# A change to a kernel

A Trainium2 kernel in raw Bass. Each change is traced through the code before it is run; then its result is given, and at the end why.

## The inputs

From the reference program:

~~~python
D_MODEL = 1024
BATCH = 1
SEQ = 128
DEPTH = 2
DEC_BATCH = 1
DEC_SEQ = 256
PAST_LEN = 128
GRID_W = 64
MIX_W = 512
HG_HEADS = 4
HG_DK = 128
HG_DV = MIX_W // HG_HEADS
HG_CHUNK = 16
ML_HEADS = 4
ML_DK = 128
ML_DV = MIX_W // ML_HEADS
ML_CHUNK = 64
MB_HEADS = 8
MB_HEADDIM = MIX_W // MB_HEADS
MB_DINNER = MIX_W
MB_GROUPS = 2
MB_DSTATE = 64
MB_CONV = 3
MB_XBC = MB_DINNER + 2 * MB_GROUPS * MB_DSTATE
MB_CHUNK = 64
D_FF = 2816
N_BRANCH = 3
N_MOD = 9
ALPHA = (2 * DEPTH) ** 0.25
BETA = (8 * DEPTH) ** -0.25
LN_EPS = 1e-5
RMS_EPS = 1e-6
IN_SIZES = (HG_HEADS * HG_DK, HG_HEADS * HG_DV, HG_HEADS * HG_DV, 2 * HG_HEADS * HG_DK,
            ML_HEADS * ML_DK, ML_HEADS * ML_DK, ML_HEADS * ML_DV, ML_HEADS * ML_DV, 2 * ML_HEADS, 2 * ML_HEADS,
            MB_DINNER, MB_XBC, 2 * MB_HEADS, N_BRANCH * D_MODEL)
D_IN = sum(IN_SIZES)
kernel_name = 'hybrid_diffusion_prefix_trunk'
~~~

The reference program's inputs, by name, type and shape:

~~~text
x_prompt: float32 [1, 128, 1024]
x_sample: float32 [1, 256, 1024]
state_hgrn: float32 [1, 2, 2, 4, 128, 128]
state_mlstm_C: float32 [1, 2, 2, 4, 128, 128]
state_mlstm_n: float32 [1, 2, 2, 4, 128]
state_mlstm_m: float32 [1, 2, 2, 4]
state_ssd: float32 [1, 2, 2, 8, 64, 64]
c: float32 [1, 1024]
c_ctx: float32 [1024]
w_mod: float32 [2, 1024, 9216]
b_mod: float32 [2, 9216]
ln_g: float32 [2, 3, 1024]
ln_b: float32 [2, 3, 1024]
ffn_w_gu: float32 [2, 2, 1024, 5632]
ffn_w_down: float32 [2, 2, 2816, 1024]
w_in: float32 [2, 1024, 8992]
hg_lb: float32 [2, 2, 512]
hg_norm_g: float32 [2, 512]
ml_gate_b: float32 [2, 2, 2, 4]
ml_norm_g: float32 [2, 512]
mb_conv_w: float32 [2, 3, 768]
mb_conv_b: float32 [2, 768]
mb_dt_bias: float32 [2, 2, 8]
mb_a_log: float32 [2, 2, 8]
mb_d: float32 [2, 8]
mb_norm_g: float32 [2, 512]
w_branch: float32 [2, 3, 512, 1024]
w_out: float32 [2, 1024, 1024]
~~~

## The kernel

This version passes the check below. Parts that the changes do not touch are left out, as marked.

~~~python
import math
from contextlib import ExitStack
import numpy as np
import concourse.bass as bass
from concourse import mybir
F32 = mybir.dt.float32
F32R = mybir.dt.float32r
U8 = mybir.dt.uint8
ALU = mybir.AluOpType
ACT = mybir.ActivationFunctionType
AX = mybir.AxisListType
P = 128
D = 1024
L = 2
NC_TOK, NL_TOK = 128, 256
T = NC_TOK + NL_TOK
NT = T // P
# ... lines 18 to 21 left out
NH = MIX // P
# ... lines 23 to 31 left out
KTHIRDS = -(-NF // KC)
# ... lines 33 to 35 left out
TM = ("hi", "hg", "mv", "mo", "mz")
def parts_of(name, first, end):
    return [(name, b, m) for b in range(first, end) for m in range(4 if name in TM else 1)]
def mods(b):
    return [("mod", b, m) for m in range(4)]
def weave(firsts, mods):
    seq, firsts = [], list(firsts)
    for n, b in enumerate(mods):
        k = len(firsts) // (len(mods) - n)
        mine, firsts = firsts[:k], firsts[k:]
        lead, last = mine[:-1], mine[-1:]
# ... lines 47 to 52 left out
def sequence(l):
    first = parts_of("gu", 0, 4)
    gap, rest = mods(0), weave(parts_of("gu", 4, U_GU), range(1, 6))
    hg, n0, nm, si, sp, n2 = (((7,), (8, 9)), (10,), (11,), (12,), (13, 14, 15), (16,)) if l < L - 1 else (
        ((7,), ()), (8,), (9,), (10,), (11, 12), ())
    return {
        "f1": (first + gap if l == 0 else gap[:3] + first + gap[3:]) + rest[:1] + [("turn", 0, 0)] + rest[1:],
        "hd": mods(6)[:3] + parts_of("gr", 0, 2) + parts_of("hf", 0, 2) + mods(6)[3:]
        + parts_of("hf", 2, 3) + [("turn", 6, 0)] + parts_of("hf", 3, 8) + parts_of("hq", 0, 4)
        + parts_of("hi", 0, 1) + parts_of("hg", 0, 1),
        "hg": weave(parts_of("mv", 0, 1) + parts_of("mo", 0, 1), hg[0]) + weave(
            parts_of("mq", 0, 4) + parts_of("mk", 0, 1), hg[1]) + parts_of("mk", 1, 4),
        "n0": parts_of("bg", 0, 1) + weave(parts_of("bg", 1, 2), n0),
        "ml": [(n, b, 0) for n, b in (("xbc", 0), ("bg", 2), ("xbc", 1), ("bg", 3), ("xbc", 2), ("bg", 4),
                                      ("xbc", 3), ("bg", 5), ("xbc", 4), ("xbc", 5))],
        "nm": weave(parts_of("mz", 0, 1), nm),
        "si": weave(parts_of("bg", 6, 12), si),
        "sp": weave(parts_of("bg", 12, 21), sp),
        "n2": weave(parts_of("bg", 21, 24), n2),
# ... lines 72 to 78 stand in the diff
U_BR, U_OUT = 12, KC
MIXER = [phase for phase in SEQ[0] if phase not in ("f1", "f2")]
U_IN = [sum(p[0] != "turn" for phase in MIXER for p in s[phase]) for s in SEQ]
U_MIX = [n + U_BR + U_OUT for n in U_IN]
U_F2 = U_FFN + 4
U_SPLIT = [U_F1 + n + U_F2 for n in U_MIX]
# ... lines 85 to 89 left out
assert U_SPLIT[0] % NSET == 0 and PER % NSET == 0
MOD_ORDER = (2, 3, 4, 5, 6, 7, 8, 0, 1)
LOW0 = UW * 5 // 16
PAR, _n = {}, 0
for _name, _w in (("bmod", 72), ("ln", 48), ("normg", 12), ("convw", 18), ("convb", 6), ("row", 4),
                  ("mbd", 8)):
    PAR[_name] = _n
# ... lines 97 to 113 stand in the diff
        end = {"at": (nc.sbuf_base + 31) // 32 * 32}
        def at(name, shape, offset, dt=F32):
            size = int(np.prod(shape[1:])) * (1 if dt == U8 else 4)
            return nc.alloc_sbuf_tensor_at(name, shape, dt, offset=offset), offset + (size + 31) // 32 * 32
        def sb(name, shape, dt=F32):
            t, end["at"] = at(name, shape, end["at"], dt)
# ... lines 120 to 130 left out
        hmask = sb("hmask", [P, 2, len(LEVELS), P // 2], U8)
# ... lines 132 to 167 left out
        (pos, hmask_in), _ = region(arena, ("pos", [P, KC, NL_TOK]), ("hmask_in", [P, 2, len(LEVELS), P // 2]))
        (t_1, t_2, t_3, t_4, x_5, wb), g0 = region(
            arena, *[(f"t_{i}", [P, NT, P]) for i in (1, 2, 3, 4)], ("x_5", [P, T]), ("wb", [P, P]))
        (gates_a, y_hg, nyn0, nyn1, nsm), mix0 = region(
            g0, ("gates_a", [P, 24 - GB, T]), ("y_hg", [P, NH, T]), ("nyn0", [P, NH, P]), ("nyn1", [P, NH, P]),
# ... lines 173 to 180 left out
        assert max(e1, e2) <= g0 + (24 - GB) * T * 4
        (q, v, kk, fd, att, hs, kT0, kT1, qa, hgate), e3 = region(
            mix0, ("q", [P, NH, T]), ("v", [P, NT, MIX]), ("kk", [P, 2, NH, T]), ("fd", [P, 2, NH, T]),
            ("att", [P, NT, NH, P]), ("hs", [P, 2, NH, P]), ("kT0", [P, NH, P]), ("kT1", [P, NH, P]),
            ("qa", [P, 2, NH, T]), ("hgate", [P, NT, MIX]))
        kT = (kT0, kT1)
        sil = [att[:, n, :, :].rearrange("p a b -> p (a b)") for n in range(2)]
        so = [qa[:, d, :, 0:P] for d in range(2)]
# ... lines 189 to 201 left out
        assert e6 <= mz0 + 6144
        cbuf = (cbuf0, cbuf1)
        (xt, bt, yx, xw0, xw1, xw2), e5 = region(
            es, ("xt", [P, NT, MIX]), ("bt", [P, NT, P]), ("yx", [P, 2, MIX]), ("xw0", [P, MIX]), ("xw1", [P, MIX]),
            ("xw2", [P, MIX]))
        xw = (xw0, xw1, xw2)
        assert e5 <= xs0
        y_mb, e7 = at("y_mb", [P, NH, T], mz0 + 6144)
        (y_hi, y_lo, zt0, zt1), e8 = region(
# ... lines 211 to 216 stand in the diff
        ps = [banks8[:, i, :] for i in range(8)]
        def sem(name):
            return ctx.enter_context(nc.semaphore(name))
        raw_loaded = [sem(f"raw_loaded{i}") for i in range(NSET)]
        w_hi = sem("w_hi")
# ... lines 222 to 232 left out
        def signal(owner, name):
            made_ = sem(name)
            per_layer.append((made_, name))
            return made_
        def passed(signal_):
            return now["l"] * next(TOTAL.get(n, 0) for s_, n in per_layer if s_ is signal_)
# ... lines 239 to 241 left out
        gate_t = signal("act", "gate_t")
        gated = signal("dve", "gated")
        act_done = signal("dve", "act_done")
        resid = signal("dve", "resid")
        ln_sq = signal("act", "ln_sq")
        ln_s = signal("dve", "ln_s")
        ln_mean = signal("dve", "ln_mean")
        ln_rs = signal("dve", "ln_rs")
        ln_bc = signal("pe", "ln_bc")
        ln_x = signal("act", "ln_x")
        ln_var = signal("dve", "ln_var")
        ln_acc = signal("pe", "ln_acc")
        ln_std = signal("act", "ln_std")
        ln_out = signal("dve", "ln_out")
        md_go = signal("dve", "md_go")
        md_t = signal("act", "md_t")
        md_hi = signal("act", "md_hi")
        md_lo = signal("dve", "md_lo")
        evac = signal("act", "evac")
        post = signal("dve", "post")
        hg_u = signal("dve", "hg_u")
        hg_m = signal("pe", "hg_m")
        hg_c = signal("dve", "hg_c")
        hg_t = signal("pe", "hg_t")
        hg_k = signal("dve", "hg_k")
        hg_p = signal("pe", "hg_p")
        hg_i = signal("pe", "hg_i")
        hg_s = signal("dve", "hg_s")
        nm_sq = signal("act", "nm_sq")
        nm_ms = signal("dve", "nm_ms")
# ... lines 272 to 307 left out
        def width(l, k):
            for first in (UD1, plans[l].UD2):
                if first <= k < first + U_DOWN and (k - first) % KTHIRDS == KTHIRDS - 1:
                    return DOWN_LAST
            return UW
        class Steps:
# ... lines 314 to 319 left out
            def done(self):
                self.eng.wait_ge(self.sem, self.off + self.n)
        UF1, UD1, UM = 0, U_GU + U_MOD1, U_F1
        BANKS = {"gu": (0, 1, 2, 3), "gr": (0, 1), "hf": (2, 3, 0, 1), "hq": (2, 3, 0, 1), "mq": (1, 0), "mk": (1, 0), "xbc": (0, 0, 0, 0, 0, 1)}
        WIDE = {"hi": (4, 5, 6), "hg": (7, 2, 3), "mv": (1, 2, 3), "mo": (1, 2, 3), "mz": (6, 4, 0)}
        GATE_BANKS = {"n0": (0, 1), "ml": (1,), "si": (0, 1), "sp": (1, 3), "n2": (0, 1, 5)}
        MOD_BANK = {"f2": 6, "f1": 4, "hg": 0, "n0": 7, "nm": 1, "si": 4, "sp": 7, "n2": 7}
        TURN_BANKS = ((4, 5, 6), (2, 3, 2), (2, 3, 2))
        OUT_BANKS = (4, 5, 0, 1, 0, 1, 0, 1)
        COST = {"fm": 42, "tm": 42, "mod": 10, "turn": 5}
        def kind_of(name):
            return "tm" if name in TM else name if name in ("mod", "turn") else "fm"
        def banks_of(phase, name, b):
# ... lines 333 to 336 left out
            if name in ("mod", "turn"):
                return (2 if phase == "hg" and b in (8, 9) else MOD_BANK[phase],)
            two = GATE_BANKS[phase] if name == "bg" else BANKS[name]
            return (two[b % len(two)],)
        class Plan:
# ... lines 342 to 404 left out
            def slots(self):
                self.FILL, self.LATE, self.XBC = {}, {}, {}
                for phase, weights in SLOTS.items():
                    here = self.parts[phase]
                    total, done = sum(COST[it[0]] for it, _, _ in here), 0
                    limits = [sum(weights[:i + 1]) / sum(weights) for i in range(len(weights))]
                    fill = [[] for _ in weights]
                    for it, m, ends in here:
                        slot = next(i for i, v in enumerate(limits) if done / total < v - 1e-9)
                        fill[slot].append((it, m, ends))
                        done += COST[it[0]]
                    for i, mine in enumerate(fill):
                        ended = [it for it, _, ends in mine if ends]
                        first = [n for n, it in enumerate(ended) if it[1][0] == "xbc"]
# ... lines 419 to 449 left out
        def _(sp):
            for dst, src in ((cond, ins["cond"]), (lb_in, ins["hg_lb"]), (bmod0, ins["bmod0"]),
                             (pick, ins["pick"])):
                sp.dma_start(dst[tuple(slice(None) for _ in dst.shape)], src).then_inc(cond_loaded, 16)
# ... lines 454 to 457 left out
            for l in range(L):
                enter(l)
                def stream(first, count, src):
                    def unit(i, k):
                        w = width(l, k)
                        sp.wait_ge(w_used, glob(l, i(1) + (k + 1)))
                        sp.dma_start(raw[in_set(k)][:, 0:w],
                                     src(i(1) + (k - first))[:, 0:w]).then_inc(raw_loaded[in_set(k)], 16)
# ... lines 466 to 495 left out
        def _(pe):
            mm = nc.tensor.matmul
# ... lines 498 to 539 left out
            def sums(j):
                pe.wait_ge(ln_s, (KC - 1) * (j + 1) + passed(ln_s))
                column(2, tb0, True)
                column(3, tb1, True)
            def broadcast(bank, at_):
# ... lines 545 to 547 left out
                last.then_inc(ln_bc, 1)
            def layer_norm(l, j):
# ... lines 550 to 559 left out
                column(2, x[:, KC - 1, :], False).then_inc(ln_acc, 1)
                pe.wait_ge(ln_sq, KC * (j + 1) + passed(ln_sq))
                column(3, sq[(KC - 1) % 2], False).then_inc(ln_acc, 1)
                pe.wait_ge(ln_mean, j + 1 + passed(ln_mean))
                broadcast(4, 0)
                gap(1)
                pe.wait_ge(ln_rs, j + 1 + passed(ln_rs))
                broadcast(5, 9)
                gap(2)
            def ffn(l, j, u0):
                pe.wait_ge(gated, NF * j + 2 + passed(gated))
                first_units(l, u0, 2 * KC * j)
                def gate_up(i, k, m):
                    unit_split(pe, l, i(1) + k)
                    if m % 2 == 0:
                        pe.wait_ge(gated, i(2) + (NF * j + m // 2 + 1) + passed(gated))
# ... lines 576 to 591 left out
                first = (UD1, my().UD2)[j]
                def down(i, k):
                    b, third = (k - first) // KTHIRDS, (k - first) % KTHIRDS
                    unit_split(pe, l, i(1) + k)
                    pe.wait_ge(act_done, NF * j + min(NF, KC * (third + 1)) + passed(act_done))
                    if third == 0:
                        pe.wait_ge(gated, NF * (j + 1) + 2 + passed(gated))
# ... lines 599 to 602 left out
                each_unit(pe, first, U_DOWN - 1, down)
                sums(2 * j)
                down(lambda n: 0, first + U_DOWN - 1)
            def project(l, item, part):
# ... lines 607 to 628 left out
                for c2 in range(2):
                    c = 2 * part + c2
                    for t in range(NT):
# ... lines 632 to 634 left out
                        mm(out, xh, wh, start=(c == 0), stop=False)
                        mm(out, xl, wh, start=False, stop=False)
                        last = mm(out, xh, wl, start=False, stop=(c == KC - 1))
                last.then_inc(w_used, 1)
            def fill(l, phase, slot):
                for item, part, _ in my().FILL[phase, slot]:
                    project(l, item, part)
# ... lines 642 to 645 left out
            def normed(l, b, phase):
                if b == 0:
                    keys_turned(0)
                    keys_turned(1)
                    fill(l, phase, 0)
                    keys_turned(2)
                    pe.wait_ge(tr_act, 7 + passed(tr_act))
                for t in range(NT):
                    n = b * NT + t
                    fill(l, phase, t + (b == 0))
# ... lines 656 to 662 left out
            def hgrn(l):
                cols = lambda t: slice(t * P, (t + 1) * P)
                fill(l, "hg", 0)
                pe.wait_ge(evac, my().first_evac["hg", 0] + NT + passed(evac))
                pe.wait_ge(hg_u, 1 + passed(hg_u))
                for t in range(NT):
                    for g in range(NH):
# ... lines 670 to 685 stand in the diff
                    d, t = HG_STATES[i]
                    if i >= 2:
                        pe.wait_ge(hg_k, i - 1 + passed(hg_k))
                    for g in range(NH):
                        last = nc.tensor.transpose(ps[2 + i % 2][:, g * P:(g + 1) * P], kk[:, d, g, cols(t)],
                                                   ident[:, :])
                    last.then_inc(hg_t, 1)
                def state(i):
                    d, t = HG_STATES[i]
                    pe.wait_ge(hg_k, i + 1 + passed(hg_k))
                    if i:
                        pe.wait_ge(hg_s, i + passed(hg_s))
                    for g in range(NH):
                        last = mm(ps[7][:, g * P:(g + 1) * P], kT[i % 2][:, g, :], v[:, t, g * P:(g + 1) * P],
                                  start=True, stop=True)
                    last.then_inc(hg_p, 1)
                def inter(d, t):
                    for g in range(NH):
# ... lines 704 to 711 stand in the diff
                for t in range(NT):
                    for g in range(NH):
                        mm(ps[4 + t][:, g * P:(g + 1) * P], att[:, t, g, :], v[:, t, g * P:(g + 1) * P],
                           start=(g == 0), stop=True, skip_group_check=True)
                pe.wait_ge(st_loaded, 16 + passed(st_loaded))
                inter(0, 1)
                inter(1, 2).then_inc(hg_i, 1)
                fill(l, "hg", len(SLOTS["hg"]) - 3)
                state(0)
                turned_keys(2)
                fill(l, "hg", len(SLOTS["hg"]) - 2)
                state(1)
                turned_keys(3)
                fill(l, "hg", len(SLOTS["hg"]) - 1)
# ... lines 726 to 729 left out
            def rows():
# ... lines 731 to 733 left out
                for i, xi in enumerate((x_1, x_2, x_3, x_4)):
# ... lines 735 to 741 left out
                mm(ps[0][:, 0:P], mean_w[:, :], dlast[:, :], start=True, stop=True).then_inc(row_p, 1)
# ... lines 743 to 751 left out
            def spread(r, rr, bank, read):
                if read > 0:
                    pe.wait_ge(pr_x, read + passed(pr_x))
                mm(ps[bank][:, 0:T], ident[:, rr:rr + 1].to_broadcast([P, P]), x_5[:, :], start=True,
                   stop=True).then_inc(pr_bc, 1)
            def mlstm(l):
                def head(h):
                    for t in range(NT):
                        c = slice(t * P, (t + 1) * P)
                        last = mm(ps[3][:, c], mk[:, h, c], mq[:, h, c], start=True, stop=True)
# ... lines 762 to 764 left out
                def second(r):
# ... lines 766 to 768 left out
                    mm(ps[6 + r % 2][:, C1:2 * C1], mq[:, h, t2 * P:(t2 + 1) * P], cs[:, d, h, :], start=True,
# ... lines 770 to 774 left out
                for r in range(8):
# ... lines 776 to 778 left out
                    fill(l, "ml", r)
# ... lines 780 to 786 left out
                    for t in range(NT):
                        last = mm(ps[4 + r % 2][:, t * C1:(t + 1) * C1], st[r % 2][:, t * P:(t + 1) * P],
# ... lines 789 to 801 left out
            def ssd(l):
                pe.wait_ge(post, POST_CV + 6 + passed(post))
# ... lines 804 to 817 left out
                def state(d, t, weighed, freed):
# ... lines 819 to 821 left out
                    mm(ps[3][:, :], bt[:, t, :], xw[d][:, :], start=True, stop=True).then_inc(sd_p, 1)
# ... lines 823 to 929 left out
            for l in range(L):
# ... lines 931 to 938 left out
                pe.wait_ge(hg_s, 4 + passed(hg_s))
# ... lines 940 to 954 left out
        def _(act):
            af = nc.scalar.activation
            step = Steps(act, act_step)
            def round_unit(turn_, s, w=UW):
                act.wait_ge(raw_loaded[s], (turn_ + 1) * 16)
                act.copy(whi[s][:, 0:w], raw[s][:, 0:w]).then_inc(w_hi, 1)
# ... lines 961 to 966 left out
            for dst, src in ((x, ins["x"]), (pos, ins["pos"]), (hmask_in, ins["hmask"]), (ident, ins["ident"]),
                             (mean_w, ins["mean_w"]), (neg, ins["neg"]), (keep, ins["keep"]), (sgn, ins["sgn"]),
                             *((pars[l], ins["par"][l]) for l in range(L))):
                act.dma_start(dst[tuple(slice(None) for _ in dst.shape)], src).then_inc(start_loads, 16)
# ... lines 971 to 976 left out
            def first_row(g):
# ... lines 978 to 980 left out
                act.copy(modrows[g % 2][0:4, :], ps[g % 2][0:4, :]).then_inc(rows0_out, 1)
# ... lines 982 to 987 left out
            def modulated(j, n, scale, bias):
# ... lines 989 to 995 left out
                act.copy(h_hi[:, n, :], ht[n % 2][:, :]).then_inc(md_hi, 1)
            def squared(j, n):
                act.wait_ge(resid, 2 + KC * j + n + 1 + passed(resid))
                if n >= 2:
                    act.wait_ge(ln_s, (KC - 1) * j + n - 1 + passed(ln_s))
                af(sq[n % 2][:, :], x[:, n, :], ACT.Square).then_inc(ln_sq, 1)
            def layer_norm(l, j):
# ... lines 1003 to 1009 left out
                af(std[:, 6:9], std[:, 6:9], ACT.Sqrt, scale=ALPHA ** 2, bias=eps[:, 0:1]).then_inc(ln_std, 1)
# ... lines 1011 to 1013 left out
                for n in range(KC):
                    act.wait_ge(ln_out, KC * j + n + 1 + passed(ln_out))
# ... lines 1016 to 1026 left out
            def ffn(l, j, u0):
                def gate_up(i, k, m, gate):
# ... lines 1029 to 1031 left out
                    if m % 2:
                        unit_done(act, l, i(1) + gate)
                        act.wait_ge(gated, i(2) + (m // 2 + NF * j + 1) + passed(gated))
                        af(tb[jj][:, :], ps[2 * jj][:, 0:T], ACT.Tanh, scale=0.5).then_inc(gate_t, 1)
# ... lines 1036 to 1058 left out
                for b in range(KC):
                    first = (UD1, my().UD2)[j] + KTHIRDS * b
                    for k in range(KTHIRDS):
                        ahead(l, first + k)
# ... lines 1063 to 1068 left out
                else:
                    unit_done(act, l, units[-1])
                    if kind == "mod" and what[1] + passed(turned):
                        act.wait_ge(turned, what[1] + passed(turned))
                for n in range(len(banks)):
                    body(n, ps[banks[n]]).then_inc(evac, 1)
            def conv_out(b, bank):
                act.wait_ge(sd_w, b + 1 + passed(sd_w))
                af(bank[:, 0:T], cbuf[b % 2][:, :], ACT.Tanh).then_inc(cv_t, 1)
            def fill_out(l, phase, slot, led=()):
                if slot:
                    late_out(l, phase, slot - 1)
                for item, part, ends in my().FILL[phase, slot]:
                    if item[0] != "turn" and item[2][part] not in led:
                        ahead(l, item[2][part] - 1)
                    if ends and item not in my().LATE[phase, slot]:
                        gate_out(l, item)
            def late_out(l, phase, slot):
                for item in my().LATE[phase, slot]:
                    gate_out(l, item)
            def held_out(l, phase):
                late_out(l, phase, len(SLOTS[phase]) - 1)
            def tmp_free(buf_user):
                if buf_user > 0:
                    act.wait_ge(post, buf_user + passed(post))
            def normed(l, b, src, groups, width, phase):
                lnp = PAR["normg"] + 4 * b
                dst = (y_hg, y_ml, y_mb)[b]
                def turned_out(t):
                    act.wait_ge(nm_tr, b * NT + t + 1 + passed(nm_tr))
                    for g in range(NH):
                        last = af(dst[:, g, t * P:(t + 1) * P], ps[TURN_BANKS[b][t]][:, g * P:(g + 1) * P], ACT.Copy,
                                  scale=pars[now["l"]][:, lnp + g:lnp + g + 1])
                    last.then_inc(nm_out, 1)
                flat = dst[:, :, :].rearrange("p a b -> p (a b)")
                lead = [it[2][part] for slot in range(2) for it, part, _ in my().FILL[phase, slot] if it[0] != "turn"][:3 if b == 0 else 4]
# ... lines 1105 to 1109 left out
                for t in range(NT):
                    if t == 0 and b == 0:
                        act.wait_ge(hg_p, 4 + passed(hg_p))
# ... lines 1113 to 1116 left out
                    af(flat[:, t * MIX:(t + 1) * MIX], src(t), ACT.Square).then_inc(nm_sq, 1)
# ... lines 1118 to 1123 left out
                if b == 0:
                    fill_out(l, phase, 0, lead)
                if b == 1:
                    af(eps[:, 2 + l:3 + l], eps[:, 1:2], ACT.Tanh)
                if b == 2:
                    branch_in(0, y_hg)
# ... lines 1130 to 1132 left out
                for t in range(NT):
                    fill_out(l, phase, t + (b == 0), lead)
                    turned_out(t)
                held_out(l, phase)
            def branch_in(b, yb):
                act.wait_ge(nm_out, (b + 1) * NT + passed(nm_out))
                act.copy(y_hi[:, b, :, :], yb[:, :, :]).then_inc(br_a, 1)
            def keys_out(t):
                act.wait_ge(tr_pe, 4 + t + 1 + passed(tr_pe))
                act.copy(mkt[:, t, :], ps[(7, 3)[t % 2]][:, :]).then_inc(tr_act, 1)
            def gate_out(l, item):
# ... lines 1144 to 1149 left out
                elif what == "mod":
                    body = lambda n, bank: act.copy(modrow[0:4, :], bank[0:4, :])
                elif what == "turn":
                    body = lambda n, bank: act.copy(
# ... lines 1154 to 1158 left out
                elif what == "mv":
                    body = lambda n, bank: act.copy(va[:, n, :, 0:P],
                                                    bank[:, :].rearrange("p (a b) -> p a b", b=P))
                elif what == "mo":
                    body = lambda n, bank: af(mo[:, n, :], bank[:, :], ACT.Tanh, scale=0.5)
                else:
                    def body(n, bank):
                        tmp_free(POST_MZ)
                        return af(mz[:, n, :], bank[:, :], ACT.Tanh, scale=0.5)
                project_out(l, item, body)
            def hgrn(l):
                for slot in range(len(SLOTS["hg"])):
                    fill_out(l, "hg", slot)
                held_out(l, "hg")
                for d in range(2):
                    act.wait_ge(hg_s, 3 + d + passed(hg_s))
                    act.dma_start(outs["hgrn"][l, d], so[d]).then_inc(stored, 16)
            def rows_begun():
                act.wait_ge(row_d, 1 + passed(row_d))
                af(r_e[:, :], r_w[:, :], ACT.Abs).then_inc(row_a, 1)
                act.wait_ge(row_a, 1 + passed(row_a))
                af(r_e[:, :], r_e[:, :], ACT.Exp, scale=-1.0).then_inc(row_a, 1)
# ... lines 1181 to 1191 left out
            def rows_turned(l):
                for i, ti in enumerate((t_1, t_2, t_3, t_4)):
                    act.wait_ge(tr_pe, i + 1 + passed(tr_pe))
                    act.copy(ti[:, :, :].rearrange("p a b -> p (a b)"), ps[i % 2][:, 0:T]).then_inc(tr_act, 1)
# ... lines 1196 to 1209 left out
            def mlstm(l):
# ... lines 1211 to 1222 left out
                for r in range(8):
                    if r < 6:
                        pair(r + 2, 32 * (r % 2) + (r + 2) // 2)
                    fill_out(l, "ml", r)
# ... lines 1227 to 1229 left out
                held_out(l, "ml")
            def ssd(l):
                for t in range(NT):
                    act.wait_ge(tr_pe, 7 + 2 * t + 1 + passed(tr_pe))
                    act.copy(xt[:, t, :], ps[(5, 3)[t % 2]][:, :]).then_inc(tr_act, 1)
                    act.wait_ge(tr_pe, 7 + 2 * t + 2 + passed(tr_pe))
                    act.copy(bt[:, t, :], ps[(6, 7)[t % 2]][:, 0:P]).then_inc(tr_act, 1)
                    fill_out(l, "si", t)
                fill_out(l, "si", 3)
                act.wait_ge(sd_o, 1 + passed(sd_o))
                act.dma_start(outs["ssd"][l, 0], ho0[:, :, :]).then_inc(stored, 16)
                fill_out(l, "si", 4)
                act.wait_ge(sd_o, 4 + passed(sd_o))
                act.dma_start(outs["ssd"][l, 1], ho1[:, :, :]).then_inc(stored, 16)
                fill_out(l, "si", 5)
                held_out(l, "si")
                pair(8, 64)
                pair(9, 96)
                for r in range(16):
                    if r < 14:
                        pair(10 + r, 64 + 32 * (r % 2) + (r + 2) // 2)
                    fill_out(l, "sp", r)
# ... lines 1252 to 1337 left out
        def _(dve):
# ... lines 1339 to 1398 left out
            def layer_norm(l, j):
                mean, rs = ps[4][:, 0:T], ps[5][:, 0:T]
                dve.wait_ge(ln_acc, 2 * j + 1 + passed(ln_acc))
                cp(std[:, 0:3], ps[2][:, 0:3]).then_inc(ln_mean, 1)
                dve.wait_ge(ln_mean, j + 1 + passed(ln_mean))
                step(tt(std[:, 3:6], std[:, 0:3], std[:, 0:3], ALU.mult))
                step.done()
                dve.wait_ge(ln_acc, 2 * j + 2 + passed(ln_acc))
# ... lines 1407 to 1409 left out
                dve.wait_ge(ln_std, j + 1 + passed(ln_std))
                nc.vector.reciprocal(std[:, 9:12], std[:, 6:9]).then_inc(ln_rs, 1)
                dve.wait_ge(ln_bc, 2 * j + 1 + passed(ln_bc))
                for n in range(2):
                    centred(n)
                dve.wait_ge(ln_bc, 2 * j + 2 + passed(ln_bc))
                step.done()
                for n in range(KC + 1):
                    if n < KC:
                        tt(x[:, n, :], x[:, n, :], rs, ALU.mult).then_inc(ln_out, 1)
# ... lines 1420 to 1434 left out
            def ffn(l, j, u0):
                n0 = step.n
                def pair_done(i, f, jj, up):
                    dve.wait_ge(gate_t, f + (NF * j + 1) + passed(gate_t))
# ... lines 1439 to 1443 left out
                    stt(vb[jj][:, :], sbf[jj][:, :], 0.5, ps[2 * jj + 1][:, 0:T], ALU.mult,
                        ALU.mult).then_inc(gated, 1)
                    dve.wait_ge(gated, f + (NF * j + 3) + passed(gated))
# ... lines 1447 to 1475 left out
            def down(l, j):
                lnp = PAR["ln"] + 16 * j
                if j < 2 or l < L - 1:
                    first = (3 * j + 3) % 9
# ... lines 1480 to 1486 left out
                def summed(n):
# ... lines 1488 to 1493 left out
                    dve.wait_ge(ln_sq, KC * j + n + 1 + passed(ln_sq))
                    tt(tb1[:, :] if n == KC - 2 else ps[7][:, 0:T], sq0[:, :] if n == 1 else ps[7][:, 0:T],
                       sq[n % 2][:, :], ALU.add).then_inc(ln_s, 2 if n == 1 else 1)
                    dve.wait_ge(ln_s, (KC - 1) * j + n + 1 + passed(ln_s))
# ... lines 1498 to 1500 left out
                first = (UD1 + KTHIRDS - 1, UM + my().U_IN + U_BR, my().UD2 + KTHIRDS - 1)[j]
                for n in range(KC):
                    unit_done(dve, l, first + (1 if j == 1 else KTHIRDS) * n)
                    bank = ps[OUT_BANKS[n] if j == 1 else n % 2]
                    for gi, (a, b_) in enumerate(GROUPS):
# ... lines 1506 to 1510 left out
            def taps(l, b):
                bank, c = ps[my().made["xbc", b][3][0]], cbuf[b % 2]
                tap = lambda j: convh[:, 3 * b + j:3 * b + j + 1]
                if b >= 2:
                    dve.wait_ge(post, POST_CV + b - 1 + passed(post))
                unit_done(dve, l, my().made["xbc", b][2][0])
                step(ts(c[:, :], bank[:, 0:T], tap(1), convh[:, 18 + b:19 + b], ALU.mult, ALU.add))
                step.done()
                for first, end in GROUPS:
                    step(stt(c[:, first + 1:end], bank[:, first:end - 1], tap(0), c[:, first + 1:end], ALU.mult,
                             ALU.add))
                step.done()
                for first, end in GROUPS:
                    last = stt(c[:, first:end - 1], bank[:, first + 1:end], tap(2), c[:, first:end - 1], ALU.mult,
                               ALU.add)
                last.then_inc(sd_w, 1)
            def conv_done(b):
                dve.wait_ge(sd_w, b + 1 + passed(sd_w))
                dve.wait_ge(cv_t, b + 1 + passed(cv_t))
                stt(xs[:, b, :], ps[my().made["xbc", b][3][0]][:, 0:T], 1.0, cbuf[b % 2][:, :], ALU.add,
                    ALU.mult).then_inc(post, 1)
            def normed(l, b, src, gate_, groups):
                flat = (y_hg, y_ml, y_mb)[b][:, :, :].rearrange("p a b -> p (a b)")
                for t in range(NT):
                    dve.wait_ge(nm_sq, b * NT + t + 1 + passed(nm_sq))
                    last = nc.vector.reduce_sum(
                        nsm[:, 0, t * groups:(t + 1) * groups],
                        flat[:, t * MIX:(t + 1) * MIX].rearrange("p (g e) -> p g e", g=groups), axis=AX.X)
# ... lines 1539 to 1543 left out
                step.done()
                for t in range(NT):
                    if b == 2 and t == 2:
                        branch_low(0, y_hg)
# ... lines 1548 to 1562 left out
            def hgrn_in():
                for item in my().items("hf", "hq"):
                    what, b = item[1]
                    dve.wait_ge(evac, my().first_evac[item[1]] + 1 + passed(evac))
                    if what == "hf":
                        d, h = b // NH, b % NH
                        ts(fd[:, d, h, :], kk[:, d, h, :], om[:, b:b + 1], lbp[:, b:b + 1], ALU.mult, ALU.add)
                        ts(kk[:, d, h, :], kk[:, d, h, :], nom[:, b:b + 1], om[:, b:b + 1], ALU.mult,
                           ALU.add).then_inc(post, 1)
                        continue
                    if b == 0:
                        dve.wait_ge(post, 8 + passed(post))
                        step(tt(y_hg[:, :, :], kk[:, 0, :, :], kk[:, 1, :, :], ALU.add))
                    stt(q[:, b, :], sil[b % 2][:, 0:T], 1.0, q[:, b, :], ALU.add, ALU.mult).then_inc(post, 1)
                    dve.wait_ge(post, 8 + b + 1 + passed(post))
                    if b == NH - 1:
                        step.done()
                        dve.sem_inc(hg_u, 1)
                    last = tt(qa[:, :, b, :], fd[:, :, b, :], q[:, b:b + 1, :].to_broadcast([P, 2, T]), ALU.mult)
                last.then_inc(hg_u, 1)
            def hgrn_gate():
                for n in range(NT):
# ... lines 1585 to 1621 stand in the diff
                        dve.wait_ge(hg_p, i - 1 + passed(hg_p))
                    cp(kT[i % 2][:, :, :], ps[2 + i % 2].rearrange("p (a b) -> p a b", b=P)).then_inc(hg_k, 1)
                def state(i):
                    d, t = HG_STATES[i]
                    dve.wait_ge(hg_p, i + 1 + passed(hg_p))
                    if t == 0:
                        cp(so[d], ps[7].rearrange("p (a b) -> p a b", b=P)).then_inc(hg_s, 1)
                        return
                    for g in range(NH):
                        last = stt(hs[:, d, g, :], hs[:, d, g, :], fd[:, d, g, t * P:t * P + 1],
                                   ps[7][:, g * P:(g + 1) * P], ALU.mult, ALU.add)
                    last.then_inc(hg_s, 1)
                step.done()
                turned_keys(0)
                turned_keys(1)
                dve.wait_ge(hg_i, 1 + passed(hg_i))
# ... lines 1638 to 1643 left out
            def rows():
# ... lines 1645 to 1650 left out
                def s_(ins):
                    step(ins)
                    step.done()
# ... lines 1654 to 1665 left out
                flat = cr[:, :, :].rearrange("p a b -> p (a b)")
                s_(nc.vector.tensor_tensor_scan(flat, keep[:, :], flat, 0.0, ALU.mult, ALU.add))
# ... lines 1668 to 1677 left out
                step.done()
# ... lines 1679 to 1702 left out
                tot = cr[:, :, P:C1].to_broadcast([P, NT, P])
# ... lines 1704 to 1737 left out
            def mlstm(l):
# ... lines 1739 to 1757 left out
                def heads(r):
# ... lines 1759 to 1762 left out
                    nm = ps[4 + r % 2][:, 0:3 * C1].rearrange("p (a b) -> p a b", b=C1)
# ... lines 1764 to 1773 left out
                    for t in range(NT):
                        dst = hout[:, t, h * P:(h + 1) * P]
# ... lines 1776 to 1802 left out
            def ssd():
# ... lines 1804 to 1855 left out
                def skipped(t):
                    dst = xw[(2, 0, 1)[t]]
# ... lines 1858 to 1915 left out
            for l in range(L):
                enter(l)
                if l == 0:
                    for _ in range(2):
                        dve.sem_inc(gated, 1)
# ... lines 1921 to 1937 left out
                for n in range(NT):
                    dve.wait_ge(evac, my().first_evac["mz", 0] + n + 1 + passed(evac))
                    stt(mz[:, n, :], mz[:, n, :], 1.0, ps[WIDE["mz"][n]][:, :], ALU.add, ALU.mult).then_inc(post, 1)
# ... lines 1941 to 1947 left out
def constants():
# ... lines 1949 to 1953 left out
    for n, h in enumerate(LEVELS):
        for d in range(2):
            asks = j // h * 2 * h + j % h + (h if d == 0 else 0)
# ... lines 1957 to 1974 left out
        K, N = w.shape[-2:]
# ... lines 1976 to 1983 left out
        n, K, N = m.shape
# ... lines 1985 to 2059 left out
OUTS = {"y": (P, KC, T), "hgrn": (L, 2, P, NH, P), "mlstm": (L, 2, NH, P, C1), "m": (L, 2, NH, 1),
        "ssd": (L, 2, P, 4, SP_)}
def returned(o):
    y = o["y"].transpose(2, 1, 0).reshape(T, D)
    hg = o["hgrn"].transpose(0, 1, 3, 2, 4)[None]
    ml = o["mlstm"][None]
    ssd = o["ssd"].reshape(L, 2, 2, 64, 4, SP_).transpose(0, 1, 2, 4, 5, 3).reshape(1, L, 2, SH, SP_, 64)
    return (y[None, :NC_TOK], y[None, NC_TOK:], hg, ml[..., :P], ml[..., P], o["m"].reshape(1, L, 2, NH), ssd)
def kernel(**inputs):
# ... lines 2069 to 2077 left out
    got = returned({n: r.results[0][f"out_{n}"] for n in OUTS})
    return tuple(np.ascontiguousarray(g) for g in got)
~~~

## The check

Each version is built for the chip and then run in the instruction-level simulator with its race detector on. The run must end, and the outputs must be finite and agree with the reference within bounds. A version can fail by a data race, a semaphore race, a deadlock, NaN or inf, wrong values, a read of memory that it has not written, or a refusal by the build. The simulator fills memory that was never written with NaN and refuses most reads of bytes that still belong to an earlier tile. The race detector takes semaphore waits and drains, with what follows from them, as order. Queue order serves between TensorE's matmuls and transposes, except in the row-tile case below; on another engine it does not order a compute instruction's write after an earlier compute instruction's read, whatever the distance. It also counts as data races, when nothing orders them, two engines on one PSUM bank and 32-partition quadrant, reads included; two matmuls from different row tiles of one tiling mode into one bank and quadrant; and two Pool instructions in which different Q7 cores both read or both write the same 16 partitions, the cores being counted from each operand's start partition. A wait on an engine's compute instruction covers its earlier compute instructions. Most reads of SBUF or PSUM bytes last written under another tensor's name are refused, padding included.

## Change 1, to the kernel above

~~~diff
--- before.py
+++ after.py
@@ -72,7 +72,7 @@
         "f2": mods(ITEMS[l] - 1) + [("turn", ITEMS[l] - 1, 0)],
     }
 SEQ = [sequence(l) for l in range(L)]
-SLOTS = {"hg": (10,) * 15 + (8,) * 3, "n0": (40, 72, 10, 6), "ml": (1,) * 8, "nm": (4, 1, 1), "si": (1,) * 6,
+SLOTS = {"hg": (10,) + (20,) * 7 + (8,) * 3, "n0": (40, 72, 10, 6), "ml": (1,) * 8, "nm": (4, 1, 1), "si": (1,) * 6,
          "sp": (1,) * 16, "n2": (6, 1, 1)}
 U_HEAD = sum(p[0] != "turn" for p in SEQ[0]["hd"])
 GB = 6
@@ -97,17 +97,16 @@
     _n += _w
 NPAR = _n
 TOTAL = {"br_a": 3, "br_hi": 8, "br_y": 3, "br_z": 12, "cv_t": 6, "act_done": 44,
-         "gate_t": 44, "gated": 44, "hg_c": 17, "hg_i": 1, "hg_k": 4, "hg_m": 17, "hg_p": 4, "hg_s": 4, "hg_t": 4,
-         "hg_u": 16, "ln_acc": 6, "ln_bc": 6, "ln_mean": 3, "ln_out": 24, "ln_rs": 3, "ln_s": 21, "ln_sq": 24, "ln_std": 3,
+         "gate_t": 44, "gated": 44, "hg_c": 10, "hg_i": 1, "hg_k": 4, "hg_m": 10, "hg_p": 4, "hg_s": 4, "hg_t": 4,
+         "hg_u": 9, "ln_acc": 6, "ln_bc": 6, "ln_mean": 3, "ln_out": 24, "ln_rs": 3, "ln_s": 21, "ln_sq": 24, "ln_std": 3,
          "ln_var": 3, "ln_x": 3,
          "md_hi": 24, "md_lo": 24, "md_t": 24, "ml_cu": 8, "ml_h": 8, "ml_i2": 8, "ml_it": 8, "ml_iw": 8,
          "ml_kw": 8, "nm_ms": 3, "nm_out": 9, "nm_sd": 3, "nm_sq": 9, "nm_tr": 9, "nm_y": 9, "post": 24, "pr_bc": 24,
          "pr_e": 24, "pr_n": 24, "pr_qk": 6, "pr_s": 24, "pr_x": 24, "resid": 24, "row_a": 6, "row_d": 4, "row_p": 1,
          "sd_o": 8, "sd_p": 8, "sd_w": 10, "sd_y": 3, "st_loaded": 48, "tr_act": 13, "tr_pe": 13}
 LEVELS = (1, 2, 4, 8, 16, 32, 64)
-HG_LEVELS = tuple((h, d) for h in LEVELS for d in range(2))
 HG_STATES = ((0, 1), (1, 2), (0, 0), (1, 0))
-assert len(SLOTS["hg"]) == len(HG_LEVELS) + 4
+assert len(SLOTS["hg"]) == len(LEVELS) + 4
 def build(nc, ins, outs):
     ctx = ExitStack()
     with ctx:
@@ -211,6 +210,22 @@
             mix0 + 6144 + GB * T * 4, ("y_hi", [P, 3, NH, T], F32R), ("y_lo", [P, 3, NH, T], F32R),
             ("zt0", [P, 2, T]), ("zt1", [P, 2, T]))
         assert e8 <= mz0 + 6144 and max(e3, e4, e7) <= 229376
+        WAY = NH * T
+        def crossed(a, first, *dims):
+            return bass.AP(tensor=a[:, 0, 0, 0:1].tensor, offset=a[:, 0, 0, 0:1].offset + first,
+                           ap=[list(a[:, 0, 0, 0:1].ap[0]), *(list(d) for d in dims)])
+        def keys_of(a, g, t, h):
+            return crossed(a, g * T + t * P, (2 * h, P // (2 * h)), (WAY + h, 2), (1, h))
+        def asks_of(a, g, t, h):
+            return crossed(a, g * T + t * P + h, (WAY - h, 2), (2 * h, P // (2 * h)), (1, h))
+        def all_keys(a, h):
+            return crossed(a, 0, (2 * h, WAY // (2 * h)), (WAY + h, 2), (1, h))
+        def all_asks(a, h):
+            return crossed(a, h, (2 * h, WAY // (2 * h)), (WAY - h, 2), (1, h))
+        def before_asks(a, h):
+            return crossed(a, 0, (2 * h, WAY // (2 * h)), (WAY + h, 2), (0, h))
+        def behind_keys(a, h):
+            return crossed(a, h, (2 * h, WAY // (2 * h)), (WAY - h, 2), (0, h))
         def gate(b, n=1):
             return gates_b[:, b:b + n, :] if b < GB else gates_a[:, b - GB:b - GB + n, :]
         banks8 = ctx.enter_context(nc.psum_tensor("ps", [P, 8, 512], F32))
@@ -670,16 +685,13 @@
                         last = mm(ps[4 + t][:, g * P:(g + 1) * P], y_hg[:, g, cols(t)], q[:, g, cols(t)], start=True,
                                   stop=True)
                     last.then_inc(hg_m, 1)
-                for j, (h, d) in enumerate(HG_LEVELS):
-                    pe.wait_ge(hg_u, max(j + 1, 2) + passed(hg_u))
-                    pe.wait_ge(hg_c, max(3, j + 2) + passed(hg_c))
+                for j, h in enumerate(LEVELS):
+                    pe.wait_ge(hg_u, 2 + j + passed(hg_u))
+                    pe.wait_ge(hg_c, 3 + j + passed(hg_c))
                     for t in range(NT):
                         for g in range(NH):
-                            n = t * NH + g
-                            bank = (6, 4)[j % 2] + n // 8
-                            asks = qa[:, d, g, cols(t)].rearrange("p (b two h) -> p b two h", two=2, h=h)
-                            last = mm(ps[bank][:, n % 8 * 64:n % 8 * 64 + 64], kk[:, d, g, cols(t)],
-                                      asks[:, :, 1 - d, :], start=True, stop=True)
+                            last = mm(ps[4 + t][:, g * P:(g + 1) * P], keys_of(kk, g, t, h), asks_of(qa, g, t, h),
+                                      start=True, stop=True)
                     last.then_inc(hg_m, 1)
                     fill(l, "hg", 1 + j)
                 def turned_keys(i):
@@ -704,8 +716,8 @@
                         last = mm(ps[4 + t][:, g * P:(g + 1) * P], qa[:, d, g, cols(t)], hs[:, d, g, :],
                                   start=False, stop=True, skip_group_check=True)
                     return last
-                pe.wait_ge(hg_u, 2 + len(HG_LEVELS) + passed(hg_u))
-                pe.wait_ge(hg_c, 3 + len(HG_LEVELS) + passed(hg_c))
+                pe.wait_ge(hg_u, 2 + len(LEVELS) + passed(hg_u))
+                pe.wait_ge(hg_c, 3 + len(LEVELS) + passed(hg_c))
                 clear("hg", 2, 3)
                 turned_keys(0)
                 turned_keys(1)
@@ -1585,37 +1597,33 @@
                     dve.wait_ge(evac, my().first_evac["hg", 0] + n + 1 + passed(evac))
                     stt(hgate[:, n, :], sil[(NH + n) % 2], 1.0, hgate[:, n, :], ALU.add, ALU.mult).then_inc(post, 1)
             def hgrn():
-                flat = lambda a, d: a[:, d, :, :].rearrange("p g t -> p (g t)")
                 halves = lambda a, h: a.rearrange("p (b two h) -> p b two h", two=2, h=h)
                 dve.wait_ge(post, 8 + NH + NT + passed(post))
                 for t in range(NT):
                     dve.wait_ge(hg_m, t + 1 + passed(hg_m))
                     tt(att[:, t, :, :], ps[4 + t].rearrange("p (g s) -> p g s", s=P),
                        ident[:, :].unsqueeze(1).to_broadcast([P, NH, P]), ALU.mult).then_inc(hg_c, 1)
-                for j, (h, d) in enumerate(HG_LEVELS):
+                for j, h in enumerate(LEVELS):
                     dve.wait_ge(hg_m, 3 + j + 1 + passed(hg_m))
-                    if d == 0:
-                        step.done()
-                    qh, kh, fh = (halves(flat(a, d), h) for a in (qa, kk, fd))
-                    nb = NH * T // (2 * h)
-                    whole = lambda two: fh[:, :, two, 0:1].to_broadcast([P, nb, h])
-                    tt(qh[:, :, 1 - d, :], qh[:, :, 1 - d, :], whole(d), ALU.mult)
-                    tt(kh[:, :, d, :], kh[:, :, d, :], whole(1 - d), ALU.mult).then_inc(hg_u, 1)
-                    lev = LEVELS.index(h)
-                    first = (6, 4)[j % 2]
-                    dst = att[:, :, :, :].rearrange("p t g s -> p (t g) s").rearrange(
-                        "p n (b two h) -> p n b two h", two=2, h=h)[:, :, :, 1 - d, :]
-                    got = banks8[:, first:first + 2, :].rearrange("p a b -> p (a b)")[:, 0:NT * NH * 64]
+                    step.done()
+                    q_, f_ = all_asks(qa, h), before_asks(fd, h)
+                    tt(q_, q_, f_, ALU.mult)
+                    k_, f_ = all_keys(kk, h), behind_keys(fd, h)
+                    tt(k_, k_, f_, ALU.mult).then_inc(hg_u, 1)
                     if j == 0:
                         dve.wait_ge(hg_c, 3 + passed(hg_c))
-                    nc.vector.copy_predicated(
-                        dst, hmask[:, d, lev:lev + 1, :].to_broadcast([P, NT * NH, 64]).rearrange(
-                            "p n (b h) -> p n b h", h=h),
-                        got.rearrange("p (n b h) -> p n b h", n=NT * NH, h=h)).then_inc(hg_c, 1)
-                    if d == 1:
-                        dve.wait_ge(hg_u, 2 + j + 1 + passed(hg_u))
-                        both = halves(fd[:, :, :, :].rearrange("p d g t -> p (d g t)"), h)
-                        step(tt(both[:, :, 0, 0:1], both[:, :, 0, 0:1], both[:, :, 1, 0:1], ALU.mult))
+                    dst = att[:, :, :, :].rearrange("p t g s -> p (t g) s").rearrange(
+                        "p n (b two h) -> p n b two h", two=2, h=h)
+                    got = banks8[:, 4:7, :].rearrange("p a b -> p (a b)").rearrange(
+                        "p (n d b h) -> p n d b h", d=2, n=NT * NH, h=h)
+                    for d in range(2):
+                        last = nc.vector.copy_predicated(
+                            dst[:, :, :, 1 - d, :], hmask[:, d, j:j + 1, :].to_broadcast([P, NT * NH, 64]).rearrange(
+                                "p n (b h) -> p n b h", h=h), got[:, :, d, :, :])
+                    last.then_inc(hg_c, 1)
+                    dve.wait_ge(hg_u, 2 + j + 1 + passed(hg_u))
+                    both = halves(fd[:, :, :, :].rearrange("p d g t -> p (d g t)"), h)
+                    step(tt(both[:, :, 0, 0:1], both[:, :, 0, 0:1], both[:, :, 1, 0:1], ALU.mult))
                 def turned_keys(i):
                     dve.wait_ge(hg_t, i + 1 + passed(hg_t))
                     if i >= 2:
~~~

### Trace

1. The diff in order.
- `SLOTS["hg"]`: weights `(10,)*15+(8,)*3` become `(10,)+(20,)*7+(8,)*3`.
- `TOTAL`: `hg_c` 17→10, `hg_m` 17→10, `hg_u` 16→9. `HG_LEVELS` is removed and the assert becomes `len(LEVELS) + 4`.
- New helpers over `[P,2,NH,T]` tensors, with `WAY = NH * T`: `crossed`, `keys_of`, `asks_of`, `all_keys`, `all_asks`, `before_asks`, `behind_keys`.
- PE level loop: one pass per h, 12 matmuls of 128 columns into banks 4, 5, 6, with waits on `hg_u` and `hg_c`.
- PE final waits use `len(LEVELS)`.
- DVE `hgrn`: one update pair per h over both directions, two `copy_predicated` from banks 4 to 6, one `fd` update.

2. Counts. `LEVELS` has 7 entries. `hg_m`: 3 diagonal increments + 7 = 10. `hg_c`: 3 + 7 = 10, because only the second copy of a level increments. `hg_u`: 2 from `hgrn_in` (`dve.sem_inc` and `last.then_inc`) + 7 = 9. All three match `TOTAL`, so `passed()` gives the right base in layer 1. There are 1+7+3 = 11 slots, and 7+4 = 11. The weights sum to 174 before and after. PE fills slot 0, then 1..7 in the loop, then 8, 9, 10 through `len(SLOTS["hg"]) - 3` and so on. ACT walks `range(11)`. Every slot is visited once on each side.

3. Elementwise addresses. WAY = 4·384 = 1536. The old update for d=0 multiplies asks at block offset h by `fd` at 0, and keys at 0 by `fd` at h. For d=1 it multiplies asks at WAY+0 by `fd` at WAY+h, and keys at WAY+h by `fd` at WAY.
- `all_asks` starts at h with way step WAY−h: h, then WAY. `before_asks`: 0, then WAY+h. These match.
- `all_keys`: 0, then WAY+h. `behind_keys`: h, then WAY. These match.
- Blocks: 1536/(2h) is 768 at h=1, 96 at h=8 and 12 at h=64. A block never crosses a head, since 384 is a multiple of 128.
- Highest `all_keys` index: (WAY−2h)+(WAY+h)+(h−1) = 3071, inside the 3072-element row. `all_asks` ends at 3071−h.

4. Does the matmul put each product where the copy expects it? `keys_of` orders columns (block, way, i), so output partition m = 2h·b + h·way + i. That equals the token position: way 0 supplies first halves and way 1 second halves. `asks_of` orders (way, block, i), so the column is 64·way + h·b + i. At h=1, column 0 is way 0, token 1, and column 64 is way 1, token 0. At h=8, column 8 is way 0, block 1, token 24. At h=64, columns 0..63 are way 0, tokens 64..127. `got` is `(n d b h)` with n=12 and d=2, giving 12·128 = 1536 = 3·512, and n = 4t+g agrees with `ps[4 + t]` at `g*P`. `dst[:, :, :, 1 - d, :]` takes tokens of the asking half. These agree.

5. The product of way-1 keys with way-0 asks is meaningless. Can it reach `att`? It lands on partitions of the asking half. The predicate body is left out at 1957 onward. In the earlier form the full `kk[:, d]` row was also multiplied and filtered by the same `hmask[:, d, lev]`. Had that mask admitted the asking half, smaller levels' entries and the diagonal would have been overwritten. Correct results from it need a key-half mask. The new index `j:j+1` equals `LEVELS.index(h)`, so the garbage stays masked out.

6. PE/DVE handshake at j=0: PE waits `hg_u` 2 and `hg_c` 3, so the diagonal reads of banks 4 to 6 are complete. DVE waits `hg_m` 4, then writes `qa` and `kk`, so the matmul reads are complete. At j=3: PE waits `hg_u` 5 (updates 0..2) and `hg_c` 6 (copies 0..2), and DVE waits `hg_m` 7. At j=6: PE waits 8 and 9, DVE waits 10. PE's tail waits `hg_u` 9 and `hg_c` 10. Each value is produced before its partner needs it. Although double buffering is gone, level j's matmuls cannot meet copy j−1, so neither a bank clash nor a cycle appears. The `hg_u` increment sits on the second `tt`, and a wait on it covers the first.

7. DVE against itself. `fd` is read by both `tt`s and then written: `dve.wait_ge(hg_u, 2 + j + 1 ...)` stands before the write. The next level's `step.done()` waits for that write before reading `fd`, and also covers both copies of the previous level, which precede it. The `qa` of level j against level j−1 is covered by the same waits. At level 0, `qa` from `hgrn_in` is ordered by `hg_m` 4, which PE reached after `hg_u` 2. The two copies within a level write disjoint columns (1−d) and only read PSUM. For j=0 `dve.wait_ge(hg_c, 3 ...)` orders the diagonal writes of `att`.

8. Other users of the banks. Fills in this phase use `mv`/`mo` on 1, 2, 3, `mq`/`mk` on 1, 0, and mods on 0 or 2. None is 4, 5 or 6. Bank 7 is no longer touched by levels and is next written by `state(0)`. The later `att`·`v` matmuls on 4+t follow `hg_c` 10. `start=True` per head clears flag bits over the whole bank but not data, and nothing accumulates in the levels, so all 512 columns hold their products.

9. Regrouped fills. Wider slots may change which items are `LATE`. That rule and the `turn` pieces are in lines left out. The printed `fill_out` performs the previous slot's late items first and `held_out` flushes the last, and order within the sequence is unchanged. No printed line shows a cycle; this stays partly unverified.

10. Operand legality. PE operands have three free dims, for instance h=1: (2,64),(1537,2),(1,1). Steps fit 16 bits, and the element dims come after a partition dim copied from the tensor's own pattern. The stationary operand was contiguous before; the Trainium skill gives start address plus step/count pairs in a 4-D layout and carries partitions in `num_active_channels`, which leaves room. The vector `tt` now needs three non-mergeable free dims, for instance (2h,k),(WAY+h,2),(0,h). The skill describes its layout as three 3-D patterns, which fits since partitions are encoded apart. `copy_predicated` keeps rank 3 as before. One PSUM input is used there, and everything is 4-byte aligned.

11. Names and bytes. `crossed` reuses the tensor behind `qa`, `kk` or `fd`, so reads carry the same name as the writes. The helpers are defined before the engine blocks. Printed uses of `flat(a, d)` in `hgrn` are gone; lines 1638 to 1643 are not visible.

12. No fault was found. The riskiest accesses are the reused banks 4 to 6, closed by `pe.wait_ge(hg_c, 3 + j ...)`, and the crossed patterns, closed by the address match in steps 3 and 4. Remaining doubt concerns builder acceptance of the strided stationary operand and hidden slot planning. The forecast is that this version should pass.

Verdict before the run: it passes the check (chance of passing: 84 in 100).

### Result

The version was refused by the build.

~~~text
AssertionError: matmul: the stationary operand (lhsT) lowers to [[3072, 128], [2, 64], [1537, 2]], which must be a [K, M] pattern with exactly one free dimension (got 3 dims including the partition dim); slice or rearrange lhsT so its free dims merge (the compiler back end: "RHS AP can only have one free dimension")
  line 2084, in kernel: build(nc, ins, outs)
  line 510, in build: @block.tensor
  line 950, in _: hgrn(l)
  line 693, in hgrn: last = mm(ps[4 + t][:, g * P:(g + 1) * P], keys_of(kk, g, t, h), asks_of(qa, g, t, h),
~~~

## Trying a fix

The build refuses the level matmul because its `lhsT` has two free dims. The message comes from the PE line with `keys_of(kk, g, t, h)` at h=1: `[2, 64]` is the blocks, `[1537, 2]` is `WAY + h` = 1536 + 1 over both ways, and the inner dim of count 1 has dropped out. No level merges these dims, since the way step is never h. Change 1 set this off by taking each key half from another direction; the earlier `kk[:, d, g, cols(t)]` was one run of 128. A repair must give the stationary operand one free dimension, and can leave the products where `got` expects them. Two matmuls per head do so: direction d goes to columns g·128 + 64·d. Reordering key columns would permute `att`'s partitions, and packing keys needs another buffer. The other printed stationary operands have one free dim.

~~~diff
--- before.py
+++ after.py
@@ -215,8 +215,4 @@
             return bass.AP(tensor=a[:, 0, 0, 0:1].tensor, offset=a[:, 0, 0, 0:1].offset + first,
                            ap=[list(a[:, 0, 0, 0:1].ap[0]), *(list(d) for d in dims)])
-        def keys_of(a, g, t, h):
-            return crossed(a, g * T + t * P, (2 * h, P // (2 * h)), (WAY + h, 2), (1, h))
-        def asks_of(a, g, t, h):
-            return crossed(a, g * T + t * P + h, (WAY - h, 2), (2 * h, P // (2 * h)), (1, h))
         def all_keys(a, h):
             return crossed(a, 0, (2 * h, WAY // (2 * h)), (WAY + h, 2), (1, h))
@@ -691,6 +687,9 @@
                     for t in range(NT):
                         for g in range(NH):
-                            last = mm(ps[4 + t][:, g * P:(g + 1) * P], keys_of(kk, g, t, h), asks_of(qa, g, t, h),
-                                      start=True, stop=True)
+                            for d in range(2):
+                                asks = qa[:, d, g, cols(t)].rearrange("p (b two h) -> p b two h", two=2, h=h)
+                                first = g * P + d * 64
+                                last = mm(ps[4 + t][:, first:first + 64], kk[:, d, g, cols(t)],
+                                          asks[:, :, 1 - d, :], start=True, stop=True)
                     last.then_inc(hg_m, 1)
                     fill(l, "hg", 1 + j)
~~~

Both matmul operands now have the forms that the passing kernel used, and the 24 outputs of a level fill the same 1536 columns in the order (n, d, b, h). The same `hmask` drops the unwanted keys. One increment per level still follows the last matmul, so `hg_m` stays 10. The main risk is hidden: the vector block was not yet built, and its crossed `tt` operands have three free dims that do not merge. Slot planning is a smaller risk. Chance of passing: 80 in 100.

The patched version passed the check.

The pass confirms that a plain stationary row cures the refusal, and the vector block with its crossed operands builds too; the patched version was not run on a chip. It adds no waits. It gives up the single matmul per token tile, head and level, so each level has 24 matmuls where change 1 had 12. One pass per level, banks 4 to 6 and the paired vector updates stay. Packing the keys into `y_hg` after the diagonal matmuls might be another place to mend; it would need its own ordering against the matmuls that read it, and rests on uses of `y_hg` in lines left out.

## Why change 1 failed

The rule that decides the case comes from the build's message: outside `perf_mode=DoubleRow`, the stationary operand must have exactly one free dimension once its dims are merged; the moving operand may keep several, as the split `asks` of the passing code show. No other level would have got through: at h=64 the block dim has count 1 and drops, but (1600,2), (1,64) remain. Before the change, `kk[:, d, g, cols(t)]` as lhsT protected these lines, and only the asks were split.

On a chip. The build refuses this version, so no program exists and nothing reaches a chip.

The trace in hindsight. Step 10 went wrong. It noted "The stationary operand was contiguous before" and then closed the point with the general layout that "leaves room". It assumed that a pattern encodable for an engine operand is legal for both matmul operands.

The printed code gave a warning. In the replaced call only the moving operand, `asks[:, :, 1 - d, :]`, was split. Other printed stationary operands, such as `mk[:, h, c]` and `att[:, t, g, :]`, also have one free dim. Testing whether the outer step 2 equals the inner extent 1537·2 would have shown that the new dims cannot merge.

Step 10's reading of the Vector operands held: the patched version keeps them and builds.

Step 5 inferred the mask's contents from the earlier version working, since the mask's body is not printed. The patched version leaves the mask use of change 1 as it was and passes. Step 12 named the strided stationary operand as a doubt but still forecast a pass.

To carry over. When a matmul's lhsT changes from a plain slice to a hand-built access pattern, drop the unit dims, merge the rest by arithmetic, and check that one free dimension remains. A moving operand or a Vector operand accepted with several dims says nothing about the stationary one.
